# A change to a kernel

A Trainium2 kernel in raw Bass for eight cores. Each change is traced through the code before it is run; then its result is given, and at the end why.

## The inputs

From the reference program:

~~~python
D_MODEL = 1024
BATCH = 1
SEQ = 512
DEPTH = 1
MEM_LEN = 256
MLA_HEADS = 8
MLA_Q_RANK = 256
MLA_KV_RANK = 128
MLA_NOPE = 64
MLA_ROPE = 32
MLA_V = 64
ROPE_THETA = 10000.0
SB_HEADS = 8
SB_HEAD_DIM = 64
X_HEADS = 4
X_HEAD_DIM = 128
D_FF = -(-8 * D_MODEL // (3 * 256)) * 256
Q_BLOCK = 128
EPS = 1e-6
SB_WIDTH = SB_HEADS * SB_HEAD_DIM
IN_SPLITS = (MLA_Q_RANK, MLA_KV_RANK, MLA_ROPE, SB_WIDTH, SB_WIDTH, SB_WIDTH, D_MODEL, D_MODEL)
D_IN = MLA_Q_RANK + MLA_KV_RANK + MLA_ROPE + 3 * SB_WIDTH + 2 * D_MODEL
kernel_name = "hybrid_mla_stickbreaking_gated_block"
_drawn_inputs = setup_inputs
def setup_inputs(seed: int = 0) -> dict:
    key = jax.random.key(seed)
    ks = jax.random.split(key, 24)
    def w(k, shape, fan_in):
        return jax.random.normal(k, shape, jnp.float32) * (fan_in ** -0.5)
    def gain(k, shape):
        return 1.0 + 0.01 * jax.random.normal(k, shape, jnp.float32)
    L = DEPTH
    return {
        "x": jax.random.normal(ks[0], (BATCH, SEQ, D_MODEL), jnp.float32),
        "mem": jax.random.normal(ks[1], (BATCH, MEM_LEN, D_MODEL), jnp.float32),
        "positions": jnp.broadcast_to(jnp.arange(SEQ, dtype=jnp.int32)[None, :], (BATCH, SEQ)),
        "g_mix": gain(ks[2], (L, D_MODEL)),
        "w_in": w(ks[3], (L, D_MODEL, D_IN), D_MODEL),
        "b_gate": 0.01 * jax.random.normal(ks[4], (L, 2, D_MODEL), jnp.float32),
        "g_q_lat": gain(ks[5], (L, MLA_Q_RANK)),
        "w_uq": w(ks[6], (L, MLA_Q_RANK, MLA_HEADS * (MLA_NOPE + MLA_ROPE)), MLA_Q_RANK),
        "g_kv_lat": gain(ks[7], (L, MLA_KV_RANK)),
        "w_ukv": w(ks[8], (L, MLA_KV_RANK, MLA_HEADS * (MLA_NOPE + MLA_V)), MLA_KV_RANK),
        "w_a_proj": w(ks[9], (L, MLA_HEADS * MLA_V, D_MODEL), MLA_HEADS * MLA_V),
        "w_b_proj": w(ks[10], (L, SB_WIDTH, D_MODEL), SB_WIDTH),
        "w_o": w(ks[11], (L, D_MODEL, D_MODEL), D_MODEL),
        "g_x": gain(ks[12], (L, D_MODEL)),
        "g_mem": gain(ks[13], (L, D_MODEL)),
        "w_xq": w(ks[14], (L, D_MODEL, X_HEADS * X_HEAD_DIM), D_MODEL),
        "w_xkv": w(ks[15], (L, D_MODEL, 2 * X_HEADS * X_HEAD_DIM), D_MODEL),
        "w_xo": w(ks[16], (L, X_HEADS * X_HEAD_DIM, D_MODEL), X_HEADS * X_HEAD_DIM),
        "g_ffn": gain(ks[17], (L, D_MODEL)),
        "w_gate": w(ks[18], (L, D_MODEL, D_FF), D_MODEL),
        "w_up": w(ks[19], (L, D_MODEL, D_FF), D_MODEL),
        "w_down": w(ks[20], (L, D_FF, D_MODEL), D_FF),
        "g_final": gain(ks[21], (D_MODEL,)),
    }
def setup_inputs(seed=0):
    import zlib
    import numpy as np
    out = dict(_drawn_inputs(seed))
    spreads = {}
    factors = {'g_mix': 8.0,
     'b_gate': 8.0,
     'g_q_lat': 8.0,
     'g_kv_lat': 8.0,
     'g_x': 8.0,
     'g_mem': 8.0,
     'g_ffn': 8.0,
     'g_final': 5.482}
    for name, (base, spread) in spreads.items():
        noise = np.random.default_rng([zlib.crc32(name.encode()), seed]).standard_normal(out[name].shape)
        drawn = base * np.exp(spread * noise) if base else spread * noise
        out[name] = __import__('jax').numpy.asarray(drawn.astype(out[name].dtype))
    for name, factor in factors.items():
        out[name] = (out[name] * factor).astype(out[name].dtype)
    return out
~~~

## The kernel

This version passes the check below. Parts that the changes do not touch are left out, as marked.

~~~python
from contextlib import ExitStack
import concourse.bass as bass
import numpy as np
from concourse import mybir
from concourse.alu_op_type import AluOpType as ALU
F32 = mybir.dt.float32
F32R = mybir.dt.float32r
I32 = mybir.dt.int32
ACT = mybir.ActivationFunctionType
AX_X = mybir.AxisListType.X
CORES = 8
P = 128
S = 512
OWN = S // CORES
D = 1024
KD = D // P
NT = S // P
MEM = 256
NH, NOPE, ROPE, DV = 8, 64, 32, 64
QK = NOPE + ROPE
QR, KVR = 256, 128
SBD = 64
PAIRS = NH // 2
XH, XD = 4, 128
FF = 2816
FB = 512
NFB = -(-FF // FB)
FN = [min(FB, FF - b * FB) for b in range(NFB)]
EPS = 1e-6
MLA_SCALE = QK ** -0.5
SB_SCALE = SBD ** -0.5
X_SCALE = XD ** -0.5
NEG = -1.0e30
HALF_PI = float(np.pi / 2)
KB = 1024
C_CQ, C_CKV, C_SBQ = 0, QR, QR + KVR + ROPE
C_SBK, C_SBV = C_SBQ + 512, C_SBQ + 1024
C_G = C_SBV + 512
VC = (KVR + ROPE + 512) // 2
VREST = VC - KVR - ROPE
R_MIX, R_X, R_MEM, R_FFN, R_FINAL, R_Q = 0, 8, 16, 24, 32, 40
R_FREQ, R_QI, R_KI, R_POS, R_FIRST, R_KV, R_END = 42, 74, 75, 79, 84, 85, 86
UNITS = ([("va", 4 * VC)] * 2 + [("cq", KD * QR), ("sbk", 2048)] + [("vb", 4 * VC)] * 2 + [("sbq", 2048)] * 2
# ... lines 44 to 47 left out
    2, 3, 4, 6, 8, 13, 18, 19, 20, 22, 24, 25, 29, 31, 32, 34, 56, 67)
U_G = (9, 14)
OFFS = [0]
for _name, _cols in UNITS:
    OFFS.append(OFFS[-1] + P * _cols)
SPLIT = (0, 1, U_SBK1, U_VB, U_VB + 1, U_SBK2, U_XK, U_XV, U_XK2, U_XV2)
PIECES = (4, 4, 2, 1, 1, 2, 1, 2, 1, 1)
WARM = 10
X_CHUNKS = ((0, 1), (1, 2), (2, 3), (3, 4), (4, 6), (6, 8))
X_CHUNK = [c for c, (k0, k1) in enumerate(X_CHUNKS) for _ in range(k0, k1)]
V_PIECES = (((0, 1), (1, 2), (2, 3), (3, 4)), ((0, 2), (2, 4)))
HI_SLOT = (0, 1, 0, 1, 0, 0, 0, 0, 0, 0)
RING, S_X, S_M, S_ROWS, S_SCORES, S_EARLY, S_KEYS, S_HIGH, S_HI, SLOTS = 7, 7, 8, 9, (10, 11), (12, 13), (15, 16), 18, 19, 20
SLOT = [S_M, 1, 6, S_M, 4, 0, 3, 5, 2, S_M, S_X, 6, 4, S_HIGH, 0, 3, 1, S_M, 6, 5, 4, 2, S_X, 16, 0, 3, 15, 1, 11, 6, 10, 13, 12, 5, 4, 2, S_ROWS, 17]
SLOT += [16, 14, 0, 15, 11, 1, 6, 3, 10, S_HI, 13, 5, 2, 12, 14, 16, 0, 15, S_ROWS, 10, 6, 3, 2, 17, 1, 0, 16, S_ROWS, 10]
TURN = [SLOT[:u + 1].count(SLOT[u]) for u in range(U_END)]
def build(nc, x, xo, mem, small, bias, ukv, stream, out):
    with ExitStack() as ctx:
        arena0 = 16512
        at = [arena0]
        def sb_at(name, shape, dt, off):
            size = int(np.prod(shape[1:])) * 4
            assert off + size <= 229344, (name, off, size)
            return nc.alloc_sbuf_tensor_at(name, shape, dt, offset=off)
        def sb(name, shape, dt=F32):
            off = at[0]
            at[0] += (int(np.prod(shape[1:])) * 4 + 31) // 32 * 32
            return sb_at(name, shape, dt, off)
        def region(size):
            off = at[0]
            at[0] += size
            return off
        def sem(name):
            return ctx.enter_context(nc.semaphore(name))
        par = sb("par", [P, R_END])
        pos_f = sb("pos_f", [P, NT + 1])
        both_sides = sb_at("both_sides", [P, 2, OWN], F32, at[0])
        sums0 = at[0]
        ang, turns, sin_t, cos_t = (sb(n, [P, NT + 1, ROPE]) for n in ("ang", "turns", "sin_t", "cos_t"))
        ident, ones = sb("ident", [P, P]), sb("ones", [P, P])
        tri_r, ones_r = (sb_at(n, [P, P], F32R, at[0] + P * 4 * i) for i, n in enumerate(("tri_r", "ones_r")))
        neg_tri, neg_ones = sb("neg_tri", [P, P]), sb("neg_ones", [P, P])
# ... lines 90 to 93 left out
        stat = sb("stat", [P, 16])
        stat_x = sb("stat_x", [P, 16])
        key_rel = sb("key_rel", [P, NT])
        xo_t = sb("xo_t", [P, KD, OWN])
        slot_x = at[0]
        x2_t, x3_t, gain_end, h_x = (sb(n, [P, KD, OWN]) for n in ("x2_t", "x3_t", "gain_end", "h_x"))
        slot_m = at[0]
        m_a, m_t = sb("m_a", [P, S]), sb("m_t", [P, KD, OWN])
# ... lines 102 to 105 left out
        sq = sb("sq", [P, KD, OWN])
        gain_row = sb_at("gain_row", [P, S], F32, slot_x + 6 * KB)
        y_t = sb_at("y_t", [P, S], F32, at[0])
        h_own = sb("h_own", [P, KD, OWN])
# ... lines 110 to 174 left out
        ps = [ctx.enter_context(nc.psum_tensor(f"ps{b}", [P, S], F32)) for b in range(8)]
# ... lines 176 to 181 left out
        dve_step, act_step = sem("dve_step"), sem("act_step")
        unit_done, stat_mm, rs_ok = sem("unit_done"), sem("stat_mm"), sem("rs_ok")
# ... lines 184 to 197 left out
        z_mm, z_ok, l_ok, sp_ok, sums_ok, w_mm, a_ok, pvb_mm, ob_ok = map(
            sem, ("z_mm", "z_ok", "l_ok", "sp_ok", "sums_ok", "w_mm", "a_ok", "pvb_mm", "ob_ok"))
        mem_stat, mn_ok, mem_hi_ok, mem_lo_ok, xv_ok, xk_ok = map(sem, ("mem_stat", "mn_ok", "mem_hi_ok", "mem_lo_ok", "xv_ok", "xk_ok"))
        tri_ok, sp_hi_ok, sp_lo_ok, after_hi_ok, after_lo_ok = map(sem, ("tri_ok", "sp_hi_ok", "sp_lo_ok", "after_hi_ok", "after_lo_ok"))
# ... lines 202 to 207 left out
        f_row_ok, f_mm, f_exp_ok, f_ok = map(sem, ("f_row_ok", "f_mm", "f_exp_ok", "f_ok"))
        sides_ok, gain_ok, gain_mm, gain_row_ok = map(sem, ("sides_ok", "gain_ok", "gain_mm", "gain_row_ok"))
        sq4_ok, end_mm, y_ok = map(sem, ("sq4_ok", "end_mm", "y_ok"))
        def fl(ap):
            return ap.bitcast(F32)
        def cut(b, n, a=0):
            return ps[b][:, a:a + n * OWN].rearrange("p (k n) -> p k n", k=n)
        def halves_of(b, n, r=slice(0, P)):
            return ps[b][r, 0:n * P].rearrange("p (k i n) -> p k n i", k=n, i=2)
        def gate_up(b):
            return ps[3 + b % 2][:, 0:2 * FN[b] * OWN // P].rearrange("p (k i n) -> p k i n", i=2, n=OWN)
        def half_of(h):
            return slice(h // 2 * OWN, (h // 2 + 1) * OWN)
        def gain(row, n):
            return par[:, row:row + n].unsqueeze(2).to_broadcast([P, n, OWN])
        def tok(t):
            return slice(t * P, (t + 1) * P)
        class Steps:
            def __init__(self, eng, s):
                self.eng, self.sem, self.n = eng, s, 0
            def link(self, ins):
                ins.then_inc(self.sem, 1)
                self.n += 1
                self.eng.wait_ge(self.sem, self.n)
        def arrived(eng, u):
            eng.wait_ge(raw_in[SLOT[u]], 16 * TURN[u])
        def split_count(s, piece=0):
            return sum(PIECES[:s]) + piece + 1
        block = ctx.enter_context(nc.Block())
        @block.sync
        def _(sp_q):
            def unit(u):
                if SLOT[u] in SLOT[:u]:
                    sp_q.wait_ge(unit_done, max(v for v in range(u) if SLOT[v] == SLOT[u]) + 1)
                elif SLOT[u] == S_HIGH:
                    sp_q.wait_ge(unit_done, U_VB + 1)
                elif SLOT[u] in S_KEYS:
                    sp_q.wait_ge(unit_done, U_SBK2 + 1)
                elif SLOT[u] in S_SCORES:
                    sp_q.wait_ge(s_min_ok, PAIRS)
                elif SLOT[u] in S_EARLY:
                    sp_q.wait_ge(uv_mm, 1)
                    sp_q.wait_ge(z_ok, NT)
                elif SLOT[u] == S_ROWS:
                    sp_q.wait_ge(w_mm, NT)
                elif SLOT[u] == S_HI:
                    sp_q.wait_ge(unit_done, U_XV2 + 1)
                elif SLOT[u] > S_X:
                    sp_q.wait_ge(pvb_mm, 2)
                c = UNITS[u][1]
                if u == U_END - 1:
                    for i, done in enumerate((last_in, raw_in[SLOT[u]])):
                        part = stream[OFFS[u] + i * P * c // 2:OFFS[u] + (i + 1) * P * c // 2]
                        sp_q.dma_start(w_raw[SLOT[u]][:, i * c // 2:(i + 1) * c // 2], part.rearrange("(p c) -> p c", p=P)).then_inc(done, 16)
                    return
                sp_q.dma_start(w_raw[SLOT[u]][:, 0:c], stream[OFFS[u]:OFFS[u + 1]].rearrange("(p c) -> p c", p=P)).then_inc(raw_in[SLOT[u]], 16)
            def x_chunk(c):
                k0, k1 = X_CHUNKS[c]
                sp_q.dma_start(x_t[:, k0:k1, :], x[P * k0 * S:P * k1 * S].rearrange("(p k n) -> p k n", p=P, n=S)).then_inc(x_in[c], 16)
            def va_piece(s, p):
                k0, k1 = V_PIECES[s][p]
                done = va_in[s][p] if p < len(va_in[s]) else raw_in[SLOT[s]]
                sp_q.dma_start(w_raw[SLOT[s]][:, k0 * VC:k1 * VC],
                               stream[OFFS[s] + P * k0 * VC:OFFS[s] + P * k1 * VC].rearrange("(p c) -> p c", p=P)).then_inc(done, 16)
            for k in range(4):
                x_chunk(k)
                va_piece(0, k)
            for n in range(2):
                x_chunk(4 + n)
                va_piece(1, n)
            sp_q.dma_start(xo_t[:, :, :], xo).then_inc(xo_in, 16)
            unit(U_SBK1)
            unit(U_CQ)
            for u in range(U_VB, U_END):
                unit(u)
                if u == U_SBQ:
                    sp_q.dma_start(w_kv[:, :], ukv).then_inc(ukv_in, 16)
                    sp_q.dma_start(mem_t[:, :, :], mem).then_inc(mem_in, 16)
            for i in range(2):
                sp_q.wait_ge(y_ok, i + 1)
                sp_q.dma_start(out[:, i * 256:(i + 1) * 256], y_t[:, i * 256:(i + 1) * 256]).then_inc(y_out, 16)
            sp_q.wait_ge(y_out, 32)
        @block.tensor
        def _(pe):
            def three(acc, l_hi, l_lo, r_hi, r_lo, start, stop):
                pe.matmul(acc, l_hi, r_hi, start=start, stop=False)
                pe.matmul(acc, l_hi, r_lo, start=False, stop=False)
                return pe.matmul(acc, l_lo, r_hi, start=False, stop=stop)
            def by_depth(u, acts, bank, n, k_first=0, kts=4, start=True, stop=True):
                arrived(pe, u)
                w = w_raw[SLOT[u]]
                for kk in range(kts):
                    half = slice(kk % 2 * OWN, (kk % 2 + 1) * OWN)
                    last = pe.matmul(ps[bank][half, 0:n], acts[:, k_first + kk, :], w[:, kk * n:(kk + 1) * n],
                                     start=start and kk < 2, stop=stop and kk >= kts - 2)
                last.then_inc(unit_done, 1)
            def pair(u, acts, bank):
                by_depth(u, acts, bank, S, 0, 4, True, False)
                by_depth(u + 1, acts, bank, S, 4, 4, False, True)
            def by_columns(u, acts, bank, k_first, start, stop, n=S):
                arrived(pe, u)
                w = w_raw[SLOT[u]]
                kts = 2048 // (2 * n)
                for kk in range(kts):
                    for i in range(2):
                        c = (2 * kk + i) * n
                        last = pe.matmul(ps[bank][i * OWN:(i + 1) * OWN, 0:n], acts[:, k_first + kk, :], w[:, c:c + n],
                                         start=start and kk == 0, stop=stop and kk == kts - 1)
                last.then_inc(unit_done, 1)
            def quarter(u, acts, bank, k_first, part, start, stop):
                arrived(pe, u)
                w = w_raw[SLOT[u]]
                for kk in range(2):
                    for i in range(2):
                        c = (2 * kk + i) * S + part * 256
                        last = pe.matmul(ps[bank][i * OWN:(i + 1) * OWN, 0:256], acts[:, k_first + kk, :], w[:, c:c + 256],
                                         start=start and kk == 0, stop=stop and kk == 1)
                return last
            def two_units(u, acts, ready, banks, k_first, start, between):
                pe.wait_ge(*ready(0))
                quarter(u, acts, banks[0], k_first, 0, start, False)
                pe.wait_ge(*ready(1))
                quarter(u + 1, acts, banks[0], k_first + 2, 0, False, True).then_inc(left_mm, 1)
                quarter(u, acts, banks[1], k_first, 1, start, False).then_inc(unit_done, 1)
                between()
                quarter(u + 1, acts, banks[1], k_first + 2, 1, False, True).then_inc(unit_done, 1)
            def row_sums(bank, n):
                pe.wait_ge(sq_sum_ok, n)
                for half in range(2):
                    last = pe.matmul(ps[bank][half * OWN:(half + 1) * OWN, 0:1], sq_sum[:, :], ones[:, 0:1], start=True, stop=True)
                last.then_inc(stat_mm, 1)
            def statistic(bank, c, squares, n):
                for half in range(2):
                    for k in range(n):
                        last = pe.matmul(ps[bank][half * OWN:(half + 1) * OWN, c:c + 1], squares[:, k, :], ones[:, 0:1],
                                         start=k == 0, stop=k == n - 1)
                last.then_inc(stat_mm, 1)
            def flip(bank, row, n):
                for k in range(n):
                    last = pe.transpose(ps[bank][:, tok(k)], row[:, tok(k)], ident[:, :])
                return last
# ... lines 349 to 362 left out
            def ones_products(n):
                for _ in range(n):
                    pe.matmul(ps[0][:, 0:P], ones[:, :], ones[:, :], start=True, stop=True)
# ... lines 366 to 379 left out
            def sb_keys(s, m, bank):
                u = SPLIT[s]
                pe.wait_ge(lo_ok, split_count(s, m))
                for k in range(KD):
                    c = slice((m * KD + k) * P, (m * KD + k + 1) * P)
                    last = three(ps[bank][:, :], w_hi[HI_SLOT[s]][:, c], w_lo[SLOT[u]][:, c], h_hi[:, k, :], h_lo[:, k, :],
                                 k == 0, k == KD - 1)
                last.then_inc(unit_done if m else sbk_mm, 1)
            sb_keys(2, 0, 4)
            row_sums(6, 1)
            pe.wait_ge(h_own_ok, 1)
            pe.wait_ge(rs_ok, 1)
            by_depth(U_CQ, h_own, 7, QR, 0, KD)
            sb_keys(2, 1, 5)
# ... lines 394 to 396 left out
            pe.wait_ge(sq_q_ok, 1)
            pe.wait_ge(rs_ok, 2)
            statistic(6, 9, sq_q, 2)
            values(4, False)
            pe.wait_ge(sbk_ok, 1)
            pair(U_SBQ, h_own, 4)
            def mem_keys(s, bank, first=0, steps=2 * KD):
                u = SPLIT[s]
                pe.wait_ge(lo_ok, split_count(s))
                for n in range(first, first + steps):
                    h, k = n // KD, n % KD
                    c = slice((h * KD + k) * P, (h * KD + k + 1) * P)
                    last = three(ps[bank][:, h * MEM:(h + 1) * MEM], w_hi[HI_SLOT[s]][:, c], w_lo[SLOT[u]][:, c],
                                 mem_hi[:, k, :], mem_lo[:, k, :], k == 0, k == KD - 1)
                if first + steps == 2 * KD:
                    last.then_inc(unit_done, 1)
            def mem_values(s, bank, first=0, steps=2 * KD):
                u = SPLIT[s]
                for n in range(first, first + steps):
                    t, k = n // KD, n % KD
                    if t == 0:
                        pe.wait_ge(lo_ok, split_count(s, k * PIECES[s] // KD))
                    c = slice(k * 256, (k + 1) * 256)
                    last = three(ps[bank][:, t * 256:(t + 1) * 256], mem_hi[:, k, tok(t)], mem_lo[:, k, tok(t)],
                                 w_hi[HI_SLOT[s]][:, c], w_lo[SLOT[u]][:, c], k == 0, k == KD - 1)
                if first + steps == 2 * KD:
                    last.then_inc(unit_done, 1)
            pe.wait_ge(cq_t_ok, 1)
            pe.wait_ge(rs_ok, 4)
            pe.wait_ge(sbk_ok, 2)
            arrived(pe, U_UQ)
# ... lines 428 to 467 left out
            pe.wait_ge(cn_t_ok, 1)
            pe.wait_ge(rs_ok, 5)
            pe.wait_ge(q_rope_ok, 1)
            for i in range(PAIRS):
# ... lines 472 to 490 left out
            for t in (3, 2, 1, 0):
                for i in range(PAIRS):
                    last = pe.matmul(ps[t][:, tok(i)], sbk[:, i, tok(t)], sbq_diag[:, i, :], start=i == 0, stop=True, skip_group_check=True)
                last.then_inc(z_mm, 1)
            pe.wait_ge(o_lat_ok, 1)
            for i in range(PAIRS):
# ... lines 497 to 502 left out
            def add_product(t, w, hi, lo):
                pe.matmul(ps[t][:, :], w[:, :], hi, start=False, stop=True, skip_group_check=True)
                return pe.matmul(ps[t][:, :], w[:, :], lo, start=False, stop=True, skip_group_check=True)
# ... lines 506 to 515 left out
            def flip_part(n, i, bank):
                pe.wait_ge(row_ok, 2 * n + i - 1)
                for k in range(2):
                    last = pe.transpose(ps[bank][:, tok(k)], act_row[0][:, tok(2 * i + k)], ident[:, :])
                last.then_inc(comb_mm, 1)
            pe.wait_ge(xk_ok, 1)
            def values_product(n, t, pairs):
                for i in pairs:
                    bank = 6 if i < 2 else 3
                    last = pe.matmul(ps[bank][:, tok(i % 2)], sbv[:, t, tok(i)], stick[:, t, tok(i)],
                                     start=n == 0 and i % 2 == 0, stop=True, skip_group_check=True)
                return last
            pe.wait_ge(a_ok, 1)
            values_product(0, 3, range(PAIRS))
# ... lines 530 to 553 left out
            by_columns(U_XQ + 1, h_x, 4, 4, False, True, 256)
            row_sums(7, 2)
            mem_values(9, 3, 3, 2)
            pe.wait_ge(xq_row_ok, 1)
            flip(6, act_row[1], 2).then_inc(xq_mm, 1)
            mem_values(9, 3, 5, 2)
            pe.wait_ge(xq_ok, 1)
            pe.wait_ge(xk_ok, 2)
            for h in (0, 2, 1, 3):
                last = pe.matmul(ps[2][half_of(h), h % 2 * MEM:(h % 2 + 1) * MEM], xq_t[:, h, :], xk[:, h, :], start=True, stop=True)
            last.then_inc(xs_mm, 1)
            mem_values(9, 3, 7, 7)
            pe.wait_ge(xp_ok, 2)
            for h in range(2):
                for j in range(2):
                    last = pe.transpose(ps[0][:, tok(2 * h + j)], xp[:, h, tok(j)], ident[:, :])
            last.then_inc(xt_mm, 1)
            mem_values(9, 3, 14, 2)
            pe.wait_ge(xp_t_ok, 1)
            for g, bank in enumerate((1, 4)):
                pe.wait_ge(xv_ok, g + 1)
                for h in (2 * g, 2 * g + 1):
                    for j in range(2):
                        last = pe.matmul(ps[bank][:, h % 2 * OWN:(h % 2 + 1) * OWN], xv[:, j, tok(h)], xp_t[:, 2 * (h % 2) + j, half_of(h)],
                                         start=j == 0, stop=j == 1)
                last.then_inc(xpv_mm, 1)
            two_units(U_XO, xout_t, lambda j: (xout_ok, j + 1), (5, 6), 0, True, lambda: flip_part(3, 0, 7))
            def turn(b):
                pe.wait_ge(f_row_ok, b + 1)
                if b >= 2:
                    pe.wait_ge(f_ok, b - 1)
                flip(3 + b % 2, act_row[b % 2], FN[b] // P).then_inc(f_mm, 1)
            for b in range(NFB):
                kts = 1024 // FN[b]
                for j in range(KD // kts):
                    pe.wait_ge(h_f_ok, (j * kts + kts - 1) // 4 + 1)
                    by_columns(U_F + 4 * b + j, h_f, b % 2, j * kts, j == 0, (j + 1) * kts == KD, FN[b])
                    if b + j == 0:
                        flip_part(3, 1, 2)
                    if b == 0 and j == 3:
                        row_sums(3, 3)
                    if b and j == 0:
                        turn(b - 1)
                    if b == 1 and j == 1:
                        pe.wait_ge(x3_ok, 2)
                        for part in range(2):
                            for k in range(2):
                                t = 4 * part + 2 * k
                                pe.matmul(ps[5 + part][:, tok(k)], x3_t[:, t:t + 2, :], ident[:, :], start=k == 0, stop=True,
                                          is_transpose=True, skip_group_check=True)
                        pe.wait_ge(gain_ok, 1)
                        for k in range(4):
                            last = pe.transpose(ps[7][:, tok(k)], gain_end[:, 2 * k:2 * k + 2, :], ident[:, :])
                        last.then_inc(gain_mm, 1)
            def onto_rows(u, part, first, kk, side, c, stop):
                return pe.matmul(ps[5 + part][side * OWN:(side + 1) * OWN, 0:256], f_t[:, first + kk, :], w_raw[SLOT[u]][:, c:c + 256],
                                 start=False, stop=stop, skip_group_check=True)
            for j in range(U_END - U_DN - 2):
                u = U_DN + j
                if j == 2:
                    turn(NFB - 1)
                pe.wait_ge(f_ok, j // 2 + 1)
                arrived(pe, u)
                for part in range(2):
                    for kk in range(2):
                        for side in range(2):
                            last = onto_rows(u, part, 2 * j, kk, side, (2 * kk + side) * S + part * 256, False)
                last.then_inc(unit_done, 1)
            pe.wait_ge(f_ok, NFB)
            arrived(pe, U_END - 2)
            for part, u in enumerate((U_END - 2, U_END - 1)):
                for kk in range(4):
                    if part == 1 and kk == 0:
                        pe.wait_ge(last_in, 16)
                    if part == 1 and kk == 2:
                        arrived(pe, u)
                    for side in range(2):
                        last = onto_rows(u, part, FF // P - 4, kk, side, (2 * kk + side) * 256, kk == 3)
                last.then_inc(unit_done, 1)
            pe.wait_ge(sides_ok, 1)
            for i in range(2):
                pe.wait_ge(sq4_ok, i + 1)
                last = pe.matmul(ps[1][:, 0:1], both_sides[:, :, :], stat_x[:, 6 + i:7 + i], start=i == 0, stop=i == 1)
            last.then_inc(end_mm, 1)
        @block.scalar
        def _(act):
            steps = Steps(act, act_step)
            def inv_rms(dst, src, size):
                steps.link(act.activation(dst, src, ACT.Ln, scale=1.0 / size, bias=eps_c[0:dst.shape[0], :]))
                act.activation(dst, dst, ACT.Exp, scale=-0.5).then_inc(rs_ok, 1)
                steps.rs += 1
                act.wait_ge(rs_ok, steps.rs)
            steps.rs = 0
            def split_hi(s, piece=0):
                u = SPLIT[s]
                if s < 2 and piece < V_PIECES[s][-1][0]:
                    act.wait_ge(va_in[s][[k0 <= piece < k1 for k0, k1 in V_PIECES[s]].index(True)], 16)
                else:
                    arrived(act, u)
                if HI_SLOT[s] in HI_SLOT[:s]:
                    act.wait_ge(unit_done, max(SPLIT[n] for n in range(s) if HI_SLOT[n] == HI_SLOT[s]) + 1)
                c = UNITS[u][1] // PIECES[s]
                part = slice(piece * c, (piece + 1) * c)
                act.activation(w_hi[HI_SLOT[s]][:, part], w_raw[SLOT[u]][:, part], ACT.Copy).then_inc(hi_ok, 1)
            act.dma_start(par[:, :], small).then_inc(small_in, 16)
            act.dma_start(b_gate[:, :, :], bias).then_inc(bias_in, 16)
# ... lines 660 to 704 left out
            def rest_out(t):
                act.activation(sbv[:, t, VREST:S], ps[t][:, 0:VC], ACT.Copy, scale=rs_tok[:, t:t + 1]).then_inc(sbv_b_ok, 1)
# ... lines 707 to 715 left out
            def gate_exp(g):
                act.wait_ge(g_ok, g + 1)
                act.activation(sig[:, g, :], sig[:, g, :], ACT.Exp, scale=-1.0).then_inc(g_exp_ok, 1)
# ... lines 719 to 727 left out
            def keys_out(u, n, bank):
                act.wait_ge(unit_done, u + 1)
                act.activation(xk[:, 2 * n:2 * n + 2, :], ps[bank][:, :].rearrange("p (h n) -> p h n", h=2), ACT.Copy).then_inc(xk_ok, 1)
            def values_out(u, n, bank):
                act.wait_ge(unit_done, u + 1)
                act.activation(xv[:, :, 256 * n:256 * (n + 1)], ps[bank][:, :].rearrange("p (t n) -> p t n", t=2), ACT.Copy).then_inc(xv_ok, 1)
            act.wait_ge(mn_ok, 1)
            act.wait_ge(unit_done, SLOT.index(S_HIGH) + 1)
            act.activation(mem_hi[:, :, :], mem_t[:, :, :], ACT.Copy).then_inc(mem_hi_ok, 1)
            split_hi(6)
# ... lines 738 to 750 left out
            def soft_hi(n):
                act.wait_ge(sp_ok, n + 1)
                act.activation(sp_hi[3 - n][:, :], sp[:, 3 - n, :], ACT.Copy).then_inc(sp_hi_ok, 1)
            def sums_hi(n):
                act.wait_ge(sums_ok, n + 1)
                act.activation(after_hi[n][:, :], sp_after[n][:, :], ACT.Copy).then_inc(after_hi_ok, 1)
# ... lines 757 to 767 left out
            def row_out(i, bank):
                act.activation(act_row[0][:, i * 256:(i + 1) * 256], ps[bank][:, 0:256], ACT.Copy).then_inc(row_ok, 1)
            def rows_out(left, u, banks):
                act.wait_ge(left_mm, left)
                row_out(0, banks[0])
                act.wait_ge(unit_done, u + 1)
                row_out(1, banks[1])
# ... lines 775 to 778 left out
            def square(i, src, ready, done):
                act.wait_ge(ready, i + 1)
                act.activation(sq[:, 4 * i:4 * i + 4, :], src[:, 4 * i:4 * i + 4, :], ACT.Square).then_inc(done, 1)
            def squares(src, ready, done):
                square(0, src, ready, done)
                square(1, src, ready, done)
# ... lines 785 to 796 left out
            for h in range(2):
                act.activation(xp[:, h, :], ps[2][:, h * MEM:(h + 1) * MEM], ACT.Exp,
                               bias=stat_x[:, 4 + h:5 + h], scale=rs_xs[:, :], accum_out=stat_x[:, 8 + h:9 + h]).then_inc(xe_ok, 1)
            act.wait_ge(xt_mm, 1)
            act.activation(xp_t[:, :, :], ps[0][:, :].rearrange("p (k n) -> p k n", k=4), ACT.Copy).then_inc(xp_t_ok, 1)
# ... lines 802 to 806 left out
            def hidden_exp(b):
                n = FN[b] // P
                act.wait_ge(f_mm, b + 1)
                if b >= 2:
                    act.wait_ge(f_ok, b - 1)
                act.activation(f_e[b % 2][:, 0:n, :], gate_up(b)[:, :, 0, :], ACT.Exp, scale=-1.0).then_inc(f_exp_ok, 1)
# ... lines 813 to 818 left out
            for i in range(2):
                act.wait_ge(unit_done, U_END - 1 + i)
                act.activation(act_row[0][:, i * 256:(i + 1) * 256], ps[5 + i][:, 0:256], ACT.Square,
                               accum_out=stat_x[:, 6 + i:7 + i]).then_inc(sq4_ok, 1)
            act.wait_ge(end_mm, 1)
            inv_rms(rs_end[:, :], ps[1][:, 0:1], D)
        @block.gpsimd
        def _(pool):
            steps = Steps(pool, pool_step)
            steps.link(pool.memset(ident[:, :], 0.0))
            steps.link(pool.affine_select(out=ident[:, :], in_=ident[:, :], compare_op=ALU.not_equal, fill=1.0, base=0,
                                          pattern=[[-1, P]], channel_multiplier=1))
            pool.memset(consts[:, 0:1], EPS)
            pool.memset(consts[:, 1:2], HALF_PI)
            pool.memset(consts[:, 2:3], 1.0)
            pool.memset(neg_ones[:, :], -1.0)
            steps.link(pool.memset(neg_tri[:, :], -1.0))
            pool.affine_select(out=neg_tri[:, :], in_=neg_tri[:, :], compare_op=ALU.is_ge, fill=0.0, base=0,
                               pattern=[[-1, P]], channel_multiplier=1).then_inc(pool_const, 1)
            pool.memset(q_diag[:, :, :], 0.0).then_inc(zero_ok, 1)
            pool.memset(sbq_diag[:, :, :], 0.0).then_inc(zero_ok, 1)
            pool.wait_ge(mem_in, 16)
            steps.link(pool.tensor_tensor(mem_sum[:, :], mem_t[:, 0, :], mem_t[:, 0, :], ALU.mult))
            for k in range(1, KD):
                steps.link(pool.tensor_tensor(mem_sq[:, :], mem_t[:, k, :], mem_t[:, k, :], ALU.mult))
                last = pool.tensor_tensor(mem_sum[:, :], mem_sum[:, :], mem_sq[:, :], ALU.add)
                if k < KD - 1:
                    steps.link(last)
            last.then_inc(memsq_ok, 1)
            pool.iota(mask_mla[:, :], [[1, S]], 0, 0, allow_small_or_imprecise_dtypes=True)
            steps.link(pool.iota(mask_sb[:, :, :], [[0, NT], [1, OWN]], 0, 0, allow_small_or_imprecise_dtypes=True))
            pool.wait_ge(small_in, 16)
            steps.link(pool.tensor_scalar(key_rel[:, :], par[:, R_KI:R_KI + NT], par[:, R_FIRST:R_FIRST + 1], None, ALU.subtract))
            pool.tensor_scalar(mask_mla[:, :], mask_mla[:, :], par[:, R_QI:R_QI + 1], NEG, ALU.is_gt, ALU.mult).then_inc(masks_ok, 1)
            for t in range(NT):
                pool.tensor_scalar(mask_sb[:, t, :], mask_sb[:, t, :], key_rel[:, t:t + 1], NEG, ALU.is_le, ALU.mult).then_inc(masks_ok, 1)
        @block.vector
        def _(dve):
            steps = Steps(dve, dve_step)
            def split_lo(s, piece=0):
                u = SPLIT[s]
                c = UNITS[u][1] // PIECES[s]
                part = slice(piece * c, (piece + 1) * c)
                dve.wait_ge(hi_ok, split_count(s, piece))
                dve.tensor_tensor(w_lo[SLOT[u]][:, part], w_raw[SLOT[u]][:, part], fl(w_hi[HI_SLOT[s]][:, part]), ALU.subtract).then_inc(lo_ok, 1)
            dve.memset(ones[:, :], 1.0).then_inc(warm_ok, 1)
            dve.wait_ge(small_in, 16)
            def square_sum(k):
                return dve.tensor_tensor(x_sq[:, 0, :], x_sq[:, 0, :], x_sq[:, k, :], ALU.add)
# ... lines 868 to 881 left out
            dve.wait_ge(xo_in, 16)
            dve.tensor_tensor(h_own[:, :, :], xo_t[:, :, :], gain(R_MIX, KD), ALU.mult).then_inc(h_own_ok, 1)
            def add_squares(ready, n):
                dve.wait_ge(ready, n)
                dve.reduce_sum(sq_sum[:, :], sq[:, :, :].rearrange("p k n -> p n k"), AX_X).then_inc(sq_sum_ok, 1)
            dve.wait_ge(rs_ok, 1)
            dve.wait_ge(unit_done, 2)
            for t in range(NT):
# ... lines 890 to 907 left out
            def gate_row(g):
                dve.wait_ge(unit_done, U_G[g] + 4)
                dve.wait_ge(bias_ok, g + 1)
                dve.scalar_tensor_tensor(out=sig[:, g, :], in0=ps[4 + g][:, :], scalar=rs_own[:, :], in1=sig[:, g, :],
                                         op0=ALU.mult, op1=ALU.add).then_inc(g_ok, 1)
            dve.wait_ge(cq_mm, 1)
            dve.reduce_sum(cq_sum[:, :, :], halves_of(7, 2), AX_X).then_inc(cq_sum_ok, 1)
            dve.wait_ge(cq_sum_ok, 1)
            dve.tensor_tensor(cq_t[:, :, :], cq_sum[:, :, :], gain(R_Q, 2), ALU.mult).then_inc(cq_t_ok, 1)
            split_lo(4)
            def rope(out, tmp, src, trig):
                h = ROPE // 2
                dve.tensor_tensor(tmp(0, h), src(h, ROPE), trig(sin_t, 0, h), ALU.mult)
                dve.tensor_tensor(tmp(h, ROPE), src(0, h), trig(sin_t, h, ROPE), ALU.mult)
                steps.link(dve.tensor_tensor(out, src(0, ROPE), trig(cos_t, 0, ROPE), ALU.mult))
                return dve.tensor_tensor(out, out, tmp(0, ROPE), ALU.add)
# ... lines 924 to 928 left out
            dve.tensor_copy(kr[:, :, :, :], kr_one[:, :, :].unsqueeze(2).to_broadcast([P, NT, PAIRS, ROPE])).then_inc(kr_ok, 1)
            dve.wait_ge(rs_ok, 3)
            for t in range(NT):
                dve.tensor_scalar(cn[:, t, :], c_raw[:, t, 0:KVR], rs_c[:, t:t + 1], None, ALU.mult).then_inc(cn_ok, 1)
            dve.tensor_scalar(rs_z[:, :], rs_tok[:, :], SB_SCALE, None, ALU.mult).then_inc(rs_z_ok, 1)
            dve.wait_ge(unit_done, U_SBQ + 2)
            dve.tensor_scalar(dve_row[1][:, :], ps[4][:, :], rs_own[:, :], None, ALU.mult).then_inc(sbq_row_ok, 1)
            dve.wait_ge(rs_ok, 4)
            dve.wait_ge(unit_done, U_UQ + 1)
            steps.link(dve.tensor_scalar(dve_row[2][:, 0:NH * ROPE], ps[6][:, 0:NH * ROPE], rs_q[:, :], None, ALU.mult))
# ... lines 939 to 941 left out
            def diagonal(dst, bank, done):
                for half in range(2):
                    r = slice(half * OWN, (half + 1) * OWN)
                    dve.reduce_sum(dst[r, :, r], halves_of(bank, PAIRS, r), AX_X).then_inc(done, 1)
# ... lines 946 to 957 left out
            def sigmoid(g):
                half = sig[:, g, :]
                dve.wait_ge(g_exp_ok, g + 1)
                steps.link(dve.tensor_scalar(half, half, 1.0, None, ALU.add))
                steps.link(dve.reciprocal(half, half))
            dve.wait_ge(rs_ok, 5)
            for k in range(KD):
                last = dve.scalar_tensor_tensor(out=mem_t[:, k, :], in0=mem_t[:, k, :], scalar=par[:, R_MEM + k:R_MEM + k + 1],
# ... lines 966 to 986 left out
            for n, t in enumerate((3, 2, 1, 0)):
                if n == 2:
                    split_lo(7, 1)
                dve.wait_ge(z_mm, n + 1)
                z = ps[t][:, :].rearrange("p (h n) -> p h n", h=NH)
                dve.scalar_tensor_tensor(out=z, in0=z, scalar=rs_z[:, t:t + 1],
                                         in1=mask_sb[:, t:t + 1, :].to_broadcast([P, NH, OWN]), op0=ALU.mult, op1=ALU.add).then_inc(z_ok, 1)
            def softplus(n):
                t = 3 - n
                dve.wait_ge(l_ok, n + 1)
                dve.scalar_tensor_tensor(out=sp[:, t, :], in0=ps[t][:, :], scalar=0.0, in1=stick[:, t, :],
                                         op0=ALU.max, op1=ALU.add).then_inc(sp_ok, 1)
                if n in (1, 2):
                    dve.wait_ge(sp_ok, n + 1)
                    if n == 2:
                        dve.wait_ge(sums_ok, 1)
                    earlier = sp[:, 3, :] if n == 1 else sp_after[0][:, :]
                    dve.tensor_tensor(sp_after[n - 1][:, :], sp[:, t, :], earlier, ALU.add).then_inc(sums_ok, 1)
            def soft_lo(n):
                t = 3 - n
                dve.wait_ge(sp_hi_ok, n + 1)
                if n < 3:
                    dve.wait_ge(sums_ok, max(n, 1))
                dve.tensor_tensor(sp_lo[:, t, :], sp[:, t, :], fl(sp_hi[t][:, :]), ALU.subtract).then_inc(sp_lo_ok, 1)
            def sums_lo(n):
                dve.wait_ge(after_hi_ok, n + 1)
                dve.wait_ge(sums_ok, 2)
                dve.tensor_tensor(after_lo[n][:, :], sp_after[n][:, :], fl(after_hi[n][:, :]), ALU.subtract).then_inc(after_lo_ok, 1)
# ... lines 1015 to 1028 left out
            def halves(n):
                for i in range(2):
                    dve.wait_ge(comb_mm, 2 * n + i - 1)
                    yield i, slice(4 * i, 4 * i + 4)
# ... lines 1033 to 1055 left out
            def residual(n, new, old, banks, added, h, row, done=None):
                for i, f in halves(n):
                    dve.tensor_tensor(new[:, f, :], cut(banks[i], 4), old[:, f, :], ALU.add).then_inc(added, 1)
                    dve.wait_ge(added, i + 1)
                    ins = dve.tensor_tensor(h[:, f, :], new[:, f, :], gain(row + 4 * i, 4), ALU.mult)
                    if done:
                        ins.then_inc(done, 1)
                return ins
            residual(2, x2_t, xo_t, (0, 1), x2_ok, h_x, R_X, h_x_ok)
            dve.wait_ge(stat_mm, 2)
            add_squares(sq2_ok, 2)
            dve.wait_ge(xq_mm, 1)
            dve.tensor_copy(xq_t[:, :, :], cut(6, XH)).then_inc(xq_ok, 1)
            dve.wait_ge(rs_ok, 6)
            steps.link(dve.tensor_scalar(rs_xs[:, :], rs_x[:, :], X_SCALE, None, ALU.mult))
            dve.wait_ge(xs_mm, 1)
            steps.link(dve.reduce_max(stat_x[:, 0:2], ps[2][:, :].rearrange("p (h n) -> p h n", h=2), AX_X))
            dve.tensor_scalar(stat_x[:, 4:6], stat_x[:, 0:2], rs_xs[:, :], -1.0, ALU.mult, ALU.mult).then_inc(xmax_ok, 1)
            dve.wait_ge(xe_ok, 2)
            steps.link(dve.reciprocal(stat_x[:, 12:14], stat_x[:, 8:10]))
            for h in range(2):
                dve.tensor_scalar(xp[:, h, :], xp[:, h, :], stat_x[:, 12 + h:13 + h], None, ALU.mult).then_inc(xp_ok, 1)
            for g, bank in enumerate((1, 4)):
                dve.wait_ge(xpv_mm, g + 1)
                dve.tensor_copy(xout_t[:, 2 * g:2 * g + 2, :], cut(bank, 2)).then_inc(xout_ok, 1)
            residual(3, x3_t, x2_t, (7, 2), x3_ok, h_f, R_FFN, h_f_ok)
            dve.wait_ge(stat_mm, 4)
            add_squares(sq3_ok, 2)
            dve.tensor_copy(gain_end[:, :, :], gain(R_FINAL, KD)).then_inc(gain_ok, 1)
            dve.tensor_tensor(both_sides[:, :, :], ident[:, 0:OWN].unsqueeze(1).to_broadcast([P, 2, OWN]),
                              ident[:, OWN:P].unsqueeze(1).to_broadcast([P, 2, OWN]), ALU.add).then_inc(sides_ok, 1)
            for b in range(NFB):
                n = FN[b] // P
                e, s = f_e[b % 2][:, 0:n, :], f_s[b % 2][:, 0:n, :]
                dve.wait_ge(f_exp_ok, b + 1)
                steps.link(dve.tensor_scalar(s, e, 1.0, None, ALU.add))
                steps.link(dve.reciprocal(s, s))
                steps.link(dve.tensor_tensor(s, gate_up(b)[:, :, 0, :], s, ALU.mult))
                dve.tensor_tensor(f_t[:, 4 * b:4 * b + n, :], gate_up(b)[:, :, 1, :], s, ALU.mult).then_inc(f_ok, 1)
                if b == 1:
                    dve.wait_ge(gain_mm, 1)
                    dve.tensor_copy(gain_row[:, :], ps[7][:, :]).then_inc(gain_row_ok, 1)
            dve.wait_ge(gain_row_ok, 1)
            dve.wait_ge(rs_ok, 8)
            for i in range(2):
                c = slice(i * 256, (i + 1) * 256)
                dve.scalar_tensor_tensor(out=y_t[:, c], in0=ps[5 + i][:, 0:256], scalar=rs_end[:, :], in1=gain_row[:, c],
                                         op0=ALU.mult, op1=ALU.mult).then_inc(y_ok, 1)
def kernel(x, mem, positions, g_mix, w_in, b_gate, g_q_lat, w_uq, g_kv_lat, w_ukv, w_a_proj, w_b_proj, w_o, g_x, g_mem,
           w_xq, w_xkv, w_xo, g_ffn, w_gate, w_up, w_down, g_final):
    import numpy as _np
    import concourse.bacc as _bacc
    from concourse import mybir as _mybir
    from concourse.bass_utils import run_bass_kernel_spmd as _run
# ... lines 1110 to 1113 left out
    def rows(w):
        return w.reshape(-1, P, w.shape[1]).transpose(1, 0, 2)
    def by_k(w, per):
        r = rows(w)
        return [r[:, k:k + per, :].reshape(P, -1) for k in range(0, r.shape[1], per)]
    def by_tile(w):
        r = rows(w).reshape(P, KD, -1, P).transpose(0, 2, 1, 3)
        return [r[:, m:m + 2].reshape(P, -1) for m in range(0, r.shape[1], 2)]
    def blocks(w, n=S):
        return [w[:, c:c + n] for c in range(0, w.shape[1], n)]
    def by_sides(w):
        tiles = blocks(w, P)
        return by_k(cat(tiles[0::2] + tiles[1::2], 1), 2048 // w.shape[1])
    v_cols = cat([w_in[:, C_CKV:C_SBQ], w_in[:, C_SBV:C_G]], 1)
    uq = w_uq.reshape(QR, NH, QK)
# ... lines 1129 to 1144 left out
    def feature_rows(a):
        return _np.ascontiguousarray(a.T.reshape(-1, P, a.shape[0]).transpose(1, 0, 2))
# ... lines 1147 to 1164 left out
    args = [nc.dram_tensor(n, a.shape, _mybir.dt.from_np(a.dtype), kind="ExternalInput").ap() for n, a in in_maps[0].items()]
    args.append(nc.dram_tensor("y", (P, S), _mybir.dt.float32, kind="ExternalOutput").ap())
# ... lines 1167 to 1170 left out
~~~

## The check

Each version is built for the chip and then run in the instruction-level simulator with its race detector on. The run must end, and the outputs must be finite and agree with the reference within bounds. A version can fail by a data race, a semaphore race, a deadlock, NaN or inf, wrong values, a read of memory that it has not written, or a refusal by the build. The simulator fills memory that was never written with NaN and refuses most reads of bytes that still belong to an earlier tile.

## Change 1, to the kernel above

~~~diff
--- before.py
+++ after.py
@@ -57,9 +57,9 @@
 X_CHUNK = [c for c, (k0, k1) in enumerate(X_CHUNKS) for _ in range(k0, k1)]
 V_PIECES = (((0, 1), (1, 2), (2, 3), (3, 4)), ((0, 2), (2, 4)))
 HI_SLOT = (0, 1, 0, 1, 0, 0, 0, 0, 0, 0)
-RING, S_X, S_M, S_ROWS, S_SCORES, S_EARLY, S_KEYS, S_HIGH, S_HI, SLOTS = 7, 7, 8, 9, (10, 11), (12, 13), (15, 16), 18, 19, 20
-SLOT = [S_M, 1, 6, S_M, 4, 0, 3, 5, 2, S_M, S_X, 6, 4, S_HIGH, 0, 3, 1, S_M, 6, 5, 4, 2, S_X, 16, 0, 3, 15, 1, 11, 6, 10, 13, 12, 5, 4, 2, S_ROWS, 17]
-SLOT += [16, 14, 0, 15, 11, 1, 6, 3, 10, S_HI, 13, 5, 2, 12, 14, 16, 0, 15, S_ROWS, 10, 6, 3, 2, 17, 1, 0, 16, S_ROWS, 10]
+RING, S_X, S_M, S_ROWS, S_SCORES, S_EARLY, S_KEYS1, S_H, S_HIGH, S_HI, SLOTS = 7, 7, 8, 9, (10, 11), 12, 13, (15, 16), 18, 19, 20
+SLOT = [S_M, S_X, 0, 1, 2, S_M, 3, S_X, 0, 4, 1, 5, S_HIGH, 2, 6, S_M, S_X, 4, 1, 0, 5, 3, 15, 6, S_X, 4, 2, 10, 1, 11, 16, S_KEYS1, 12, 0, 5, 3]
+SLOT += [S_ROWS, 14, 6, 15, 17, 2, 10, 11, 16, 1, 4, S_KEYS1, 12, 0, 3, 14, 6, 15, 2, 10, 16, 4, S_KEYS1, 0, 3, 12, 2, 10, 16, S_KEYS1, 3]
 TURN = [SLOT[:u + 1].count(SLOT[u]) for u in range(U_END)]
 def build(nc, x, xo, mem, small, bias, ukv, stream, out):
     with ExitStack() as ctx:
@@ -241,13 +241,15 @@
                     sp_q.wait_ge(unit_done, max(v for v in range(u) if SLOT[v] == SLOT[u]) + 1)
                 elif SLOT[u] == S_HIGH:
                     sp_q.wait_ge(unit_done, U_VB + 1)
-                elif SLOT[u] in S_KEYS:
+                elif SLOT[u] in S_H:
                     sp_q.wait_ge(unit_done, U_SBK2 + 1)
                 elif SLOT[u] in S_SCORES:
                     sp_q.wait_ge(s_min_ok, PAIRS)
-                elif SLOT[u] in S_EARLY:
+                elif SLOT[u] == S_EARLY:
                     sp_q.wait_ge(uv_mm, 1)
                     sp_q.wait_ge(z_ok, NT)
+                elif SLOT[u] == S_KEYS1:
+                    sp_q.wait_ge(z_mm, NT)
                 elif SLOT[u] == S_ROWS:
                     sp_q.wait_ge(w_mm, NT)
                 elif SLOT[u] == S_HI:
@@ -563,6 +565,11 @@
                 last = pe.matmul(ps[2][half_of(h), h % 2 * MEM:(h % 2 + 1) * MEM], xq_t[:, h, :], xk[:, h, :], start=True, stop=True)
             last.then_inc(xs_mm, 1)
             mem_values(9, 3, 7, 7)
+            pe.wait_ge(rs_ok, 6)
+            pe.wait_ge(gain_ok, 1)
+            for k in range(4):
+                last = pe.transpose(ps[7][:, tok(k)], gain_end[:, 2 * k:2 * k + 2, :], ident[:, :])
+            last.then_inc(gain_mm, 1)
             pe.wait_ge(xp_ok, 2)
             for h in range(2):
                 for j in range(2):
@@ -577,6 +584,7 @@
                         last = pe.matmul(ps[bank][:, h % 2 * OWN:(h % 2 + 1) * OWN], xv[:, j, tok(h)], xp_t[:, 2 * (h % 2) + j, half_of(h)],
                                          start=j == 0, stop=j == 1)
                 last.then_inc(xpv_mm, 1)
+            pe.wait_ge(gain_row_ok, 1)
             two_units(U_XO, xout_t, lambda j: (xout_ok, j + 1), (5, 6), 0, True, lambda: flip_part(3, 0, 7))
             def turn(b):
                 pe.wait_ge(f_row_ok, b + 1)
@@ -601,10 +609,6 @@
                                 t = 4 * part + 2 * k
                                 pe.matmul(ps[5 + part][:, tok(k)], x3_t[:, t:t + 2, :], ident[:, :], start=k == 0, stop=True,
                                           is_transpose=True, skip_group_check=True)
-                        pe.wait_ge(gain_ok, 1)
-                        for k in range(4):
-                            last = pe.transpose(ps[7][:, tok(k)], gain_end[:, 2 * k:2 * k + 2, :], ident[:, :])
-                        last.then_inc(gain_mm, 1)
             def onto_rows(u, part, first, kk, side, c, stop):
                 return pe.matmul(ps[5 + part][side * OWN:(side + 1) * OWN, 0:256], f_t[:, first + kk, :], w_raw[SLOT[u]][:, c:c + 256],
                                  start=False, stop=stop, skip_group_check=True)
@@ -619,6 +623,10 @@
                         for side in range(2):
                             last = onto_rows(u, part, 2 * j, kk, side, (2 * kk + side) * S + part * 256, False)
                 last.then_inc(unit_done, 1)
+            def both_sums(i):
+                pe.wait_ge(sides_ok, 1)
+                pe.wait_ge(sq4_ok, i + 1)
+                return pe.matmul(ps[1][:, 0:1], both_sides[:, :, :], stat_x[:, 6 + i:7 + i], start=i == 0, stop=i == 1)
             pe.wait_ge(f_ok, NFB)
             arrived(pe, U_END - 2)
             for part, u in enumerate((U_END - 2, U_END - 1)):
@@ -626,15 +634,12 @@
                     if part == 1 and kk == 0:
                         pe.wait_ge(last_in, 16)
                     if part == 1 and kk == 2:
+                        both_sums(0)
                         arrived(pe, u)
                     for side in range(2):
                         last = onto_rows(u, part, FF // P - 4, kk, side, (2 * kk + side) * 256, kk == 3)
                 last.then_inc(unit_done, 1)
-            pe.wait_ge(sides_ok, 1)
-            for i in range(2):
-                pe.wait_ge(sq4_ok, i + 1)
-                last = pe.matmul(ps[1][:, 0:1], both_sides[:, :, :], stat_x[:, 6 + i:7 + i], start=i == 0, stop=i == 1)
-            last.then_inc(end_mm, 1)
+            both_sums(1).then_inc(end_mm, 1)
         @block.scalar
         def _(act):
             steps = Steps(act, act_step)
@@ -1066,6 +1071,7 @@
             add_squares(sq2_ok, 2)
             dve.wait_ge(xq_mm, 1)
             dve.tensor_copy(xq_t[:, :, :], cut(6, XH)).then_inc(xq_ok, 1)
+            dve.tensor_copy(gain_end[:, :, :], gain(R_FINAL, KD)).then_inc(gain_ok, 1)
             dve.wait_ge(rs_ok, 6)
             steps.link(dve.tensor_scalar(rs_xs[:, :], rs_x[:, :], X_SCALE, None, ALU.mult))
             dve.wait_ge(xs_mm, 1)
@@ -1075,13 +1081,14 @@
             steps.link(dve.reciprocal(stat_x[:, 12:14], stat_x[:, 8:10]))
             for h in range(2):
                 dve.tensor_scalar(xp[:, h, :], xp[:, h, :], stat_x[:, 12 + h:13 + h], None, ALU.mult).then_inc(xp_ok, 1)
+            dve.wait_ge(gain_mm, 1)
+            dve.tensor_copy(gain_row[:, :], ps[7][:, :]).then_inc(gain_row_ok, 1)
             for g, bank in enumerate((1, 4)):
                 dve.wait_ge(xpv_mm, g + 1)
                 dve.tensor_copy(xout_t[:, 2 * g:2 * g + 2, :], cut(bank, 2)).then_inc(xout_ok, 1)
             residual(3, x3_t, x2_t, (7, 2), x3_ok, h_f, R_FFN, h_f_ok)
             dve.wait_ge(stat_mm, 4)
             add_squares(sq3_ok, 2)
-            dve.tensor_copy(gain_end[:, :, :], gain(R_FINAL, KD)).then_inc(gain_ok, 1)
             dve.tensor_tensor(both_sides[:, :, :], ident[:, 0:OWN].unsqueeze(1).to_broadcast([P, 2, OWN]),
                               ident[:, OWN:P].unsqueeze(1).to_broadcast([P, 2, OWN]), ALU.add).then_inc(sides_ok, 1)
             for b in range(NFB):
@@ -1092,9 +1099,6 @@
                 steps.link(dve.reciprocal(s, s))
                 steps.link(dve.tensor_tensor(s, gate_up(b)[:, :, 0, :], s, ALU.mult))
                 dve.tensor_tensor(f_t[:, 4 * b:4 * b + n, :], gate_up(b)[:, :, 1, :], s, ALU.mult).then_inc(f_ok, 1)
-                if b == 1:
-                    dve.wait_ge(gain_mm, 1)
-                    dve.tensor_copy(gain_row[:, :], ps[7][:, :]).then_inc(gain_row_ok, 1)
             dve.wait_ge(gain_row_ok, 1)
             dve.wait_ge(rs_ok, 8)
             for i in range(2):
~~~

### Trace

1. The hunks in order.
 - Constants: `S_KEYS` becomes `S_H`, `S_EARLY` shrinks from (12, 13) to 12, and `S_KEYS1 = 13` is new. `SLOT` is rewritten, and `TURN` follows from it.
 - sync `unit`: slots 15 and 16 wait under `S_H`. Slot 12 keeps `uv_mm` and `z_ok`. Slot 13 now waits `z_mm`, NT.
 - tensor: the four `gain_end` transposes into ps[7] move ahead of the `xp_ok` wait, behind `rs_ok` 6 and `gain_ok`. There is a new `gain_row_ok` wait before `two_units`, and the old transposes at b == 1 go.
 - tensor tail: `both_sums(0)` runs in the middle of unit 66, `both_sums(1)` at the end (ps[1], stat_x columns 6 and 7).
 - vector: the `gain_end` copy moves after `xq_t`, and the `gain_row` copy moves after `xp_ok`.

2. Do the constants unpack? There are eleven names and eleven values: RING 7, S_X 7, S_M 8, S_ROWS 9, (10, 11), 12, 13, (15, 16), 18, 19, 20. `S_HIGH` stays 18. The first list has 36 entries and the second 31, together 67, which is the last printed unit constant and agrees with the old 38 + 29. Slot 19 is now unused, so the `S_HI` branch is dead. Lines 110 to 174 build the slots and are left out.

3. Run of slot waits, `max(v...) + 1`.
 - Start: units 0 and 1 go by `va_piece` into slots 8 and 7. Units 3 and 2 take 1 and 0, first use. Unit 4 takes 2. Unit 5 takes 8 after `unit_done` 1, unit 7 takes 7 after 2, unit 10 takes 1 after 4, and unit 12 takes 18 after `U_VB + 1` = 5.
 - Middle: 16 on 7 after 8, 24 on 7 after 17, 25 on 4 after 18, 27 on 10 after `s_min_ok` 4, 31 on 13 after `z_mm` 4, 36 on 9 after `w_mm` 4.
 - End: 64 on 16 after 57, 65 on 13 after 59, 66 on 3 after 61.
 Every reuse names an earlier unit, and matmuls complete in program order (the Trainium skill's TensorE page), so a count covers the reads before it. No reuse waits on a unit queued behind it.

4. Do counts of arrival still agree? `arrived` waits `16 * TURN[u]`. Slot 7 carries units 1, 7, 16 and 24, turns 1 to 4. For unit 1, `va_piece` sends its last piece to `raw_in[SLOT[s]]`, one increment of 16. The next DMA on that semaphore waits for `unit_done` 2. Unit 66 puts one half on `last_in` and one on `raw_in[3]`, so its turn is one increment too. The counts are not mixed between transfers in flight.

5. Can the SP queue starve the tensor queue? Unit 27 waits for attention scores, which sit before the later projections. Units up to 26 are already queued, and their waits reach only `unit_done` 18. Unit 28 needs `unit_done` 19. Exact consumer order for units 18 to 28 is partly left out; the printed waits show no cycle.

6. Slot 13 loses `uv_mm` and `z_ok`. Which bytes lie under it is left out. The new wait `z_mm` 4 follows the last read of `sbk` in `pe.matmul(ps[t][:, tok(i)], sbk[:, i, tok(t)], sbq_diag[:, i, :], ...)`. `sbk`, sliced as four pairs of 512 columns, would fill 8 KiB, one slot, and the name `S_KEYS1` matches. If the slot holds only keys, the wait suffices; the printed lines give nothing against it.

7. `act.wait_ge(unit_done, SLOT.index(S_HIGH) + 1)` before `mem_hi` falls from 14 to 13, since slot 18 now carries unit 12. Slot 18 is next to nothing else afterwards in `SLOT`, so its only weight reader is covered. Whether `mem_hi` or `mem_lo` touches bytes read by unit 13 is left out. The expression follows the slot by construction.

8. Slot 7 is `slot_x`, holding x2_t (+0), x3_t (+2 KiB), gain_end (+4 KiB) and h_x (+6 KiB). Its last unit is now 24. x2_t is first written by `residual(2, ...)`, after `comb_mm` from a transpose that follows the left half of the output projection on the tensor queue. A tensor instruction later than unit 24's matmuls therefore gates it. The new early `gain_end` copy follows `xq_mm`, later still.

9. `gain_row` lies at `slot_x + 6 * KB`, exactly h_x. Is h_x still read when the vector engine writes it early? Last reader: `by_columns(U_XQ + 1, h_x, ...)`. The vector waits `gain_mm` 1, incremented by a transpose after those matmuls. That closes the overwrite. Later tenants: the old version wrote `gain_row` at b == 1 while h_f was still to be read, so h_f is elsewhere; `x3_t` ends at +4 KiB.

10. Bank 7. `row_sums(7, 2)` leaves a column there that `inv_rms` reads in its `Ln`. `steps.link` waits for the Ln, then Exp raises `rs_ok`; the vector uses `rs_x` after `rs_ok` 6, so that is this statistic. The tensor waits `rs_ok` 6 before the transposes, so reader and writer do not meet in the bank. The vector reads ps[7] after `gain_mm`, and `flip_part(3, 0, 7)` follows the new `gain_row_ok` wait. Closed on both sides. Other banks in use meanwhile are 0 to 4, different banks from 7.

11. Cycle among these waits? Vector: xq_t, gain_end (`gain_ok`), rs_ok 6, max, xp, then `gain_mm`, gain_row, then `xpv_mm`. Tensor: xq_mm, xs_mm, rs_ok 6, gain_ok, gain_mm, xp_ok, xt_mm, xpv_mm, gain_row_ok. Each wait points back at something issued without it. `gain_end` is written before the read under `gain_ok`.

12. Removed block at b == 1: `gain_ok` went with it, and `x3_ok` 2 still guards the x3_t transposes. ps[5] and ps[6] were evacuated before `flip_part(3, 1, 2)` passed its `row_ok` wait. The dropped vector wait on `gain_mm` guarded only the moved copy.

13. `both_sums(0)` waits `sq4_ok` 1. The scalar engine raises it after `unit_done` 66, which unit 65 (part 0) has already reached, so no deadlock. ps[1] last held block 5's rows; `turn(NFB - 1)` waited `f_row_ok` 6 first. `start=i == 0` clears bits in bank 1 only; the intervening `onto_rows` writes ps[6], so the PSUM page's rule on two open groups in one bank is not touched. `both_sums(1)` then adds. stat_x column 7 is written while column 6 is read: separate bytes. ps[5] is read by the scalar engine while ps[6] is written: separate banks.

14. Weighing: no printed line yields a fault. The riskiest new access is the early `gain_row` write over h_x from bank 7, closed by `dve.wait_ge(gain_mm, 1)` and the tensor's `gain_row_ok` wait. Residual doubt sits in unseen overlays: slot 13 under `z_mm`, `mem_hi` at 13, and the early first loads. If one fails, a data race would be the form. Forecast: it passes.

Verdict before the run: it passes the check (chance of passing: 77 in 100).

### Result

The version passed the check. It also gave the right result on a Trainium2 chip.

## Why change 1 passed

A near version failed with a data race:

~~~text
PsumBankConflict: PSUM bank conflict (core 0): PE WRITE(ps7) and the earlier Activation READ(ps7) both use PSUM bank 7, partitions 0-31, and nothing orders them: the earlier instruction is Activation instruction #116 and engine PE is only synchronized with Activation instructions through #115.
Prior Instruction I-1843 : ACT Activation wait:S[stat_mm]>=4 out=[dt.float32@rs_x_65_set:[[1, 128], [1, 1]]] in=[dt.float32@ps7_set:[[512, 128], [1, 1]], dt.float32@consts_62_set:[[4, 128], [1, 1]], 0.0009765625, 0] func=ActivationFunctionType.Ln  update:S[act_step]++1
[cut]
~~~

From that version to this one:

~~~diff
--- before.py
+++ after.py
@@ -566,4 +566,5 @@
             last.then_inc(xs_mm, 1)
             mem_values(9, 3, 7, 7)
+            pe.wait_ge(rs_ok, 6)
             pe.wait_ge(gain_ok, 1)
             for k in range(4):
~~~

The easiest place to break was PSUM bank 7, where the change moves the four `gain_end` transposes earlier. `row_sums(7, 2)` leaves a column there, and `inv_rms` on the scalar engine reads it with `ACT.Ln` into `rs_x`. The rule, from the message and the PSUM skill page, is that two engines on the same bank and quadrant must be ordered, whatever the address.

`pe.wait_ge(gain_ok, 1)` does not give that order. The vector engine raises `gain_ok` before its own `dve.wait_ge(rs_ok, 6)`, so it says nothing of the scalar engine's Ln on bank 7. The added line `pe.wait_ge(rs_ok, 6)` does. Inside `inv_rms`, `steps.link` makes the scalar engine wait for the Ln before the Exp that raises `rs_ok`, so count 6 means the bank has been read.

The near version differs only by that line. Its message names the pair: PE WRITE(ps7) against I-1843, the Ln that waits `stat_mm` 4 and writes `rs_x`, with PE synchronized only through Activation #115, one short of #116.

In the version before the change, these transposes stood at `b == 1`, after `pe.wait_ge(gain_ok, 1)` on a copy that the vector engine made long after `dve.wait_ge(rs_ok, 6)`, so that order came indirectly.

The trace in hindsight. The forecast was right. Step 10 decided it: it names the Ln on bank 7 and the `rs_ok` 6 wait that the near version lacks. One sentence of step 13 is false, without harm: `stat_x` column 7 is not written while `both_sums(0)` reads column 6, since the scalar engine writes column 7 only after `unit_done` 67, which a later matmul on the same queue raises.

Steps 2 and 3 recount correctly: 36 + 31 = 67 entries, and units 64, 65 and 66 wait for 57, 59 and 61. Step 6 on what lies under slot 13, step 7 on `mem_hi` and step 9 on where h_f lies rested on left-out lines; step 5 also left the consumer order of units 18 to 28 open. The pass settles those doubts for the checker, and the run on the chip gave right values.

To carry over. When a PSUM write moves earlier onto a bank that another engine has just read, find the semaphore raised after that read completes, and check that the writing engine waits for it, directly or indirectly; a wait on a third engine's semaphore does not order the read if that engine had not, directly or indirectly, waited for the reader before raising it.
